# A change to a kernel

A Trainium2 kernel in Tile. Each change is traced through the code before it is run; then its result is given, and at the end why.

## The inputs

From the reference program:

~~~python
D_MODEL = 2048
BATCH = 1
SEQ = 256
DEPTH = 1
DEC_BATCH = 8
DEC_SEQ = 1
PAST_LEN = 2048
PAGE_SIZE = 128
N_HEADS = 32
N_KV_HEADS = 8
HEAD_DIM = D_MODEL // N_HEADS
GQA_GROUP = N_HEADS // N_KV_HEADS
WINDOW = 128
ROPE_THETA = 10000.0
ATTN_WIDTH = N_HEADS * HEAD_DIM
KV_WIDTH = N_KV_HEADS * HEAD_DIM
SSM_EXPAND = 2
D_INNER = SSM_EXPAND * D_MODEL
SSM_HEAD_DIM = 64
N_SSM_HEADS = D_INNER // SSM_HEAD_DIM
D_STATE = 128
N_SSM_GROUPS = 8
HEADS_PER_GROUP = N_SSM_HEADS // N_SSM_GROUPS
CONV_W = 4
CONV_DIM = D_INNER + 2 * N_SSM_GROUPS * D_STATE
CHUNK = 128
N_BRANCH = 2
D_FF = 256 * (-(-8 * D_MODEL // (3 * 256)))
EPS = 1e-6
SPLITS = (ATTN_WIDTH,
          ATTN_WIDTH + KV_WIDTH,
          ATTN_WIDTH + 2 * KV_WIDTH,
          ATTN_WIDTH + 2 * KV_WIDTH + D_INNER,
          ATTN_WIDTH + 2 * KV_WIDTH + D_INNER + CONV_DIM,
          ATTN_WIDTH + 2 * KV_WIDTH + D_INNER + CONV_DIM + N_SSM_HEADS)
kernel_name = 'hybrid_ssd_swa_sink_step'
~~~

The reference program's inputs, by name, type and shape:

~~~text
x_prompt: float32 [1, 256, 2048]
x_sample: float32 [8, 1, 2048]
cache_win_k: float32 [1, 8, 128, 8, 64]
cache_win_v: float32 [1, 8, 128, 8, 64]
state_conv: float32 [1, 8, 3, 6144]
state_ssm: float32 [1, 8, 64, 64, 128]
norm_mix_pre: float32 [1, 2048]
norm_mix_post: float32 [1, 2048]
w_in: float32 [1, 2048, 17472]
attn_sinks: float32 [1, 32]
w_attn_branch: float32 [1, 2048, 2048]
conv_w: float32 [1, 4, 6144]
conv_b: float32 [1, 6144]
dt_bias: float32 [1, 64]
a_log: float32 [1, 64]
d_skip: float32 [1, 64]
ssm_norm: float32 [1, 4096]
w_ssm_branch: float32 [1, 4096, 2048]
w_out: float32 [1, 2048, 2048]
norm_ffn_pre: float32 [1, 2048]
norm_ffn_post: float32 [1, 2048]
w_gate_up: float32 [1, 2048, 11264]
w_down: float32 [1, 5632, 2048]
~~~

## The kernel

This version passes the check below. Parts that the changes do not touch are left out, as marked.

~~~python
import concourse.bass as bass
import concourse.tile as tile
from concourse import mybir
F32 = mybir.dt.float32
F32R = mybir.dt.float32r
I32 = mybir.dt.int32
AF = mybir.ActivationFunctionType
ALU = mybir.AluOpType
P = 128
NP = 256
NS = 8
T = NP + NS
D = 2048
DFF = 5632
NH = 64
EPS = 1e-6
NEG = -1e30
C_K, C_V, C_Z, C_X, C_B, C_C, C_DT = 2048, 2560, 3072, 7168, 11264, 12288, 13312
C_GA, C_GS = 13376, 15424
CONST = [("ident", 128), ("cos", 264), ("sin", 264), ("mask", 384), ("tri", 128),
         ("ones", 128), ("ma", 4), ("selp", 32), ("mq", 4), ("selc", 32), ("dup", 128)]
COFF, _o = {}, 0
# ... lines 23 to 25 left out
NCONST = _o
def build(tc, I, O, wbufs=(3, 4, 4), gbufs=5, sbufs=((3,), (1,), (3,)), woff=0, aux="gpsimd", rr=1.4, pr=1.2, su=2, sr=1.0, hb=5, xbb=2, x0g=(0, 1, 2, 3), x0st="sync"):
    nc = tc.nc
    V, S, G, PE = nc.vector, nc.scalar, nc.gpsimd, nc.tensor
    dma, st = nc.sync.dma_start, nc.gpsimd.dma_start
    ld = getattr(nc, aux).dma_start
    def pool(name, bufs=1, side="left", **kw):
        return tc.alloc_tile_pool(name=name, bufs=bufs, side=side, reuse_waits="tile", **kw)
    gp = tc.alloc_tile_pool(name="gpsum", bufs=1, space=bass.MemoryType.PSUM)
    pp = [None, 0]
    def psum_phase(k):
        if pp[0] is not None:
            pp[0].release()
        pp[0] = tc.alloc_tile_pool(name=f"psum{k}", bufs=1, space=bass.MemoryType.PSUM, reuse_waits="tile")
        pp[1] = k
    cp = pool("const")
    wp = pool("weights")
    _n = [0]
    def uid(s):
        _n[0] += 1
        return f"{s}_{_n[0]}"
    def gps():
        return gp.tile([P, 512], F32, name=uid("g"), tag="g", bufs=gbufs)
    def sps(k=0):
        n = sbufs[pp[1]]
        k = min(k, len(n) - 1)
        return pp[0].tile([P, 512], F32, name=uid("s"), tag=f"s{k}", bufs=n[k])
    def pair():
        return pp[0].tile([P, 2, 512], F32, name=uid("w"), tag="w", bufs=1)
    psum_phase(0)
    def til(pl, shape, tag, bufs=1, dt=F32):
        return pl.tile(shape, dt, name=uid(tag), tag=tag, bufs=bufs)
    ident = til(cp, [P, P], "ident")
# ... lines 59 to 62 left out
    def con(n):
        o, w = COFF[n]
        return cst[:, o - P:o - P + w]
    cosT, sinT, maskc, tri, ones = (con(n) for n in ("cos", "sin", "mask", "tri", "ones"))
    def fr(ap):
        return ap.bitcast(F32)
    def split(src, hi, lo, scale=None, E=None):
        if scale is None:
            a = S.copy(hi, src)
            return a, (E or V).tensor_tensor(lo, src, fr(hi), ALU.subtract)
        else:
            S.mul(hi, src, scale)
            V.scalar_tensor_tensor(lo, src, scale, fr(hi), ALU.mult, ALU.subtract)
    def rsqrt(pl, srcs, npart, n, scale, eps, tag, out=None, post=None):
        x = til(pl, [P, n], tag + "x")
        h = til(pl, [P, n], tag + "h")
        y = til(pl, [P, n], tag + "y") if out is None else out
        t = til(pl, [P, n], tag + "t")
        if len(srcs) > 1:
            V.memset(x, 1.0)
        for d, src in srcs:
            V.tensor_scalar(d(x), src, scale, eps, ALU.mult, ALU.add)
        x, h, y, t = (a[:npart] for a in (x, h, y, t))
        V.tensor_scalar(y.bitcast(I32), x.bitcast(I32), -0.5, float(0x5F3759DF), ALU.mult, ALU.add)
        V.tensor_scalar(h, x, -0.5, None, ALU.mult)
        for k in range(3):
            V.tensor_tensor(t, y, y, ALU.mult)
            V.tensor_tensor(t, t, h, ALU.mult)
            if k == 2 and post is not None:
                V.tensor_tensor(y, y, post, ALU.mult)
            V.scalar_tensor_tensor(y, t, 1.5, y, ALU.add, ALU.mult)
        return y
    def root(pl, tag, ps, n, scale, add):
        x, e, h, y, t = (til(pl, [P, n], tag + k) for k in "xehyt")
        if isinstance(add, float):
            V.tensor_scalar(e, ps[:, 0:n], scale, add, ALU.mult, ALU.add)
        else:
            V.scalar_tensor_tensor(e, ps[:, 0:n], scale, add, ALU.mult, ALU.add)
        V.scalar_tensor_tensor(x, ps[:, 16:16 + n], scale, e, ALU.mult, ALU.add)
# ... lines 102 to 106 left out
        V.scalar_tensor_tensor(y, t, 1.5, y, ALU.add, ALU.mult)
        return y, sq_
    def chunks(pl, nm, n):
        r = [], []
        for c in range(n):
            for a, x in zip(r, "HL"):
                a.append(til(pl, [P, T], f"{nm}{x}{c}", 1, F32R))
        return r
    side = []
    mm0 = []
    last = [None]
    def tick():
        for e in list(side):
            e[2] += e[1]
            while e[2] >= 1:
                e[2] -= 1
                try:
                    next(e[0])
                except StopIteration:
                    side.remove(e)
                    break
    def drain(g=None):
        for e in list(side):
            if g is None or e[0] is g:
                for _ in e[0]:
                    pass
                side.remove(e)
    def gemm(W, segs, nk, X, perm_heads=False, perm_rows=False, behind=None):
        XH, XL = X
        w = sum(n for _, n in segs)
        nch = w // P
        ps = [gps() for _ in range(nch)]
        for g0 in range(0, nk, 4):
            raw = til(wp, [P, 4, 512], "raw", wbufs[0])
            with tc.high_priority(offset=woff):
                o = 0
                for c0, n in segs:
                    src = W[g0 * P:(g0 + 4) * P, c0:c0 + n]
                    if perm_rows:
                        for j in range(2):
                            dma(raw[64 * j:64 * j + 64, :, o:o + n],
                                src[256 * j:256 * j + 256].rearrange("(i d) n -> d i n", d=64))
                    else:
                        last[0] = dma(raw[:, :, o:o + n], src.rearrange("(k p) n -> p k n", p=P))
                    o += n
                hl = []
                for b in range(2):
                    hi = til(wp, [P, 2, 512], "hi", wbufs[1], F32R)
                    lo = til(wp, [P, 2, 512], "lo", wbufs[2], F32R)
                    r = raw[:, 2 * b:2 * b + 2, :w]
                    if perm_heads:
                        for k in range(2):
                            rk = r[:, k].rearrange("p (j i d) -> p j i d", j=2, i=4)
                            hk, lk = (a[:, k].rearrange("p (i j d) -> p j i d", j=2, i=4) for a in (hi, lo))
                            S.copy(hk, rk)
                            V.tensor_tensor(lk, rk, fr(hk), ALU.subtract)
                    elif behind is not None and g0 + 2 * b in behind[0]:
                        with tc.issue_after(behind[0][g0 + 2 * b]):
                            S.copy(hi[:, :, :w], r)
                        with tc.issue_after(behind[1].get(g0 + 2 * b, behind[0][g0 + 2 * b])):
                            V.tensor_tensor(lo[:, :, :w], r, fr(hi[:, :, :w]), ALU.subtract)
                    else:
                        S.copy(hi[:, :, :w], r)
                        V.tensor_tensor(lo[:, :, :w], r, fr(hi[:, :, :w]), ALU.subtract)
                    hl.append((hi, lo))
            for b in range(2):
                hi, lo = hl[b]
                for m in range(nch):
                    for k in range(2):
                        kc = g0 + 2 * b + k
                        wh, wl = (a[:, k, m * P:(m + 1) * P] for a in (hi, lo))
                        f, l = kc == 0, kc == nk - 1
                        ins = PE.matmul(ps[m][:, :T], wh, XH[kc], start=f, stop=False)
                        if behind is not None:
                            mm0.append(ins.ins)
                        PE.matmul(ps[m][:, :T], wh, XL[kc], start=False, stop=False)
                        PE.matmul(ps[m][:, :T], wl, XH[kc], start=False, stop=l)
            tick()
        return ps
    win = I["w_in"]
    dt_ = tc.dram_tile
    xT_d = dt_([16, P, T], F32, name="xT_d")
    acT_d = dt_([2, NH, P], F32, name="acT_d")
    y_d = dt_([32, P, NP], F32, name="y_d")
    ts_d = dt_([16, P, T], F32, name="ts_d")
    ta_d = dt_([16, P, T], F32, name="ta_d")
    m1_d = dt_([16, P, T], F32, name="m1_d")
    h_d = dt_([NP, D], F32, name="h_d")
    rsg_d = dt_([16, P], F32, name="rsg_d")
    vn_d = dt_([NS, 512], F32, name="vn_d")
    XHp = pool("xhat", side="right")
    XH, XL = chunks(XHp, "X", 16)
    SR = pool("srec")
    ZS = til(SR, [P, NS, 32], "ZS")
    S6 = til(SR, [P, NS, 48], "S6")
    s6t = til(SR, [P, NS, 48], "s6t")
    RSp = pool("rsamp")
    RS = til(RSp, [P, 4, NS, 48], "RS")
    A0 = pool("a0")
    wz = til(A0, [P, NP], "wz")
    G.memset(wz, 0.0)
    xts = [til(A0, [P, D], f"xt{t}") for t in range(3)]
    N1 = til(A0, [P, P], "N1")
    XC = 1024
    for t in range(2):
        for c0 in range(0, D, XC):
            dma(xts[t][:, c0:c0 + XC], I["x_prompt"][t * P:t * P + P, c0:c0 + XC])
    S.dma_start(xts[2][:NS], I["x_sample"])
    S.dma_start(ident, I["consts"][:, 0:P])
    S.dma_start(N1[0:16], I["norm_mix_pre"].rearrange("(c p) -> c p", p=P))
    VR = til(A0, [P, P], "VR")
    for i, n in enumerate(("norm_mix_post", "norm_ffn_pre", "norm_ffn_post")):
        ld(VR[16 * i:16 * i + 16], I[n].rearrange("(c p) -> c p", p=P))
    VW = til(A0, [P, 5, P], "VW")
    ld(VW[0:48, 0:4, :], I["conv_w"].rearrange("k (c p) -> c k p", p=P))
    ld(VW[0:48, 4, :], I["conv_b"].rearrange("(c p) -> c p", p=P))
    VS = til(A0, [P, P], "VS")
    ld(VS[0:32], I["ssm_norm"].rearrange("(c p) -> c p", p=P))
    DS = til(A0, [P, 2], "DS")
    ld(DS[32:64], I["d_skip"].rearrange("(c h) -> c h", h=2))
    hv = til(cp, [P, 2], "hv")
    ld(hv[0:64, 0:1], I["dt_bias"].unsqueeze(1))
    ld(hv[0:64, 1:2], I["a_log"].unsqueeze(1))
    w_pre = til(cp, [P, 16], "w_pre")
    vecs = til(cp, [P, 48], "vecs")
# ... lines 232 to 238 left out
    XR = til(A0, [P, 16, T], "XR")
    xrs = [XR[:, c, :] for c in range(16)]
    sq = til(A0, [P, D], "sq")
    sv2 = til(A0, [P, XC], "sv2")
    V.memset(ss, 1.0)
    ET = mybir.EngineType
    with tc.manual_schedule(engines={ET.PE, ET.Activation, ET.DVE}):
        pw = sps()
        def busy(n):
            for _ in range(n):
                PE.matmul(pw[:, 0:NP], wz[:, 0:P], wz, start=True, stop=True)
        def turn(t, k):
            ps = gps()
            for c in range(4 * k, 4 * k + 4):
                PE.transpose(ps[:, (c % 4) * P:(c % 4 + 1) * P], xts[t][:, c * P:(c + 1) * P], ident)
            return XR[:, 4 * k:4 * k + 4, t * P:(t + 1) * P], ps[:, :].rearrange("p (c n) -> p c n", c=4)
        busy(7)
        S.activation(sq[:NS], xts[2][:NS], AF.Square, accum_out=ss[:NS, 2:3])
        for h in range(2):
            S.activation(sq[:, h * XC:h * XC + XC], xts[0][:, h * XC:h * XC + XC], AF.Square, accum_out=s4[:, h:h + 1])
            for k in (2 * h, 2 * h + 1):
                V.tensor_copy(*turn(0, k))
        pn = sps()
        PE.transpose(pn[:, 0:16], N1[:16], ident[:16, :16])
        for c in range(16):
            PE.transpose(pn[:, 128 + 8 * c:136 + 8 * c], xts[2][:NS, c * P:(c + 1) * P], ident[:NS, :NS])
        S.activation(sq[:, :XC], xts[1][:, :XC], AF.Square, accum_out=s4[:, 2:3])
        S.copy(w_pre, pn[:, 0:16])
        S.copy(XR[:, :, NP:T], pn[:, 128:256].rearrange("p (c n) -> p c n", c=16))
# ... lines 268 to 274 left out
        busy(3)
        rs = rsqrt(cp, [(lambda a: a, ss)], P, 3, 1.0 / D, EPS, "rx")
        rbx = gps()
        for t, n in enumerate((P, P, NS)):
            PE.transpose(rbx[:, t * P:t * P + n], rs[:n, t:t + 1].broadcast_to([n, P]), ident[:n, :n])
        busy(2)
        rbx = rbx[:, :T]
    for c in range(0, 16, 4):
        st(xT_d[c:c + 4].rearrange("c p t -> p c t"), XR[:, c:c + 4, :])
    first = {0: xr_end.ins}, {}
    for c in range(16):
        xf = til(A0, [P, T], "xf", 3)
        V.scalar_tensor_tensor(xf, xrs[c], w_pre[:, c:c + 1], rbx, ALU.mult, ALU.mult)
        a, b = split(xf, XH[c], XL[c])
        first[0][c + 1] = a.ins
        first[1][c - 1] = b.ins
    pss0 = gemm(win, [(C_B, 512)], 16, (XH, XL), behind=first)
    dma(cst, I["consts"][:, P:])
    V.tensor_copy(VS[32:64].rearrange("c (h p) -> c h p", h=2), DS[32:64].unsqueeze(2).broadcast_to([32, 2, 64]))
    ps = sps()
    with tc.issue_after(mm0[16]):
        for k in range(5):
            PE.transpose(ps[:, 48 * k:48 * k + 48], VW[:48, k, :], ident[:48, :48])
# ... lines 298 to 301 left out
    ps = sps()
    with tc.issue_after(mm0[16]):
        PE.transpose(ps[:, 0:48], VR[:48], ident[:48, :48])
    V.tensor_copy(vecs, ps[:, 0:48])
    A0.release()
    X = (XH, XL)
    MS = til(cp, [P, 2, 8], "MS")
    A2 = pool("a2")
    CPk = til(A2, [P, 3, 48], "CPk")
    def conv(ps, cid, dst):
        R = til(A2, [P, 3 + NP], "R", 3)
        u = til(A2, [P, NP], "u", 3)
        th = til(A2, [P, NP], "th", 2)
        G.memset(R[:, 0:3], 0.0)
        S.copy(R[:, 3:], ps[:, :NP])
        S.copy(RS[:, 3, :, cid], ps[:, NP:T])
        G.tensor_copy(CPk[:, :, cid], R[:, NP:NP + 3])
        S.activation(u, R[:, 0:NP], AF.Identity, bias=cbh[:, cid:cid + 1], scale=cw[:, 0, cid:cid + 1])
        for k in range(1, 4):
            V.scalar_tensor_tensor(u, R[:, k:k + NP], cw[:, k, cid:cid + 1], u, ALU.mult, ALU.add)
        S.activation(th, u, AF.Tanh)
        V.scalar_tensor_tensor(dst, th, 1.0, u, ALU.add, ALU.mult)
    def decays():
        dtT = til(cp, [P, T], "dtT")
        daS = til(cp, [P, 2 * NS], "daS")
        tokm = til(cp, [P, 2, NH], "dtk")
        ac = til(cp, [P, 2, NH], "ac")
        DF = til(cp, [P, 2, NH], "DF")
        dc1 = til(cp, [P, 32], "dc1")
        psd = gemm(win, [(C_DT, P)], 16, X)[0]
        h_ = slice(0, NH)
        d1, d2, d3 = (til(A2, [P, 1024], "y1", 3) for _ in range(3))
        u, e, s, z, q, dA = (a[h_, T * i:T * i + T] for a in (d1, d2) for i in range(3))
        V.tensor_scalar(u, psd[h_, :T], hv[h_, 0:1], None, ALU.add)
        V.scalar_tensor_tensor(e, u, -1.0, u, ALU.mult, ALU.max)
        S.activation(e, e, AF.Exp, scale=-1.0)
        V.tensor_scalar(s, e, 2.0, None, ALU.add)
        V.reciprocal(s, s)
        V.tensor_tensor(s, s, e, ALU.mult)
        V.tensor_tensor(z, s, s, ALU.mult)
        V.tensor_scalar(q, z, 1.0 / 17, None, ALU.mult)
        for k in (15, 13, 11, 9, 7, 5, 3):
            V.scalar_tensor_tensor(q, q, 1.0 / k, z, ALU.add, ALU.mult)
        V.scalar_tensor_tensor(q, q, 1.0, s, ALU.add, ALU.mult)
        V.tensor_scalar(q, q, 2.0, None, ALU.mult)
        V.scalar_tensor_tensor(dtT[h_], u, 0.0, q, ALU.max, ALU.add)
        na = til(cp, [P, 1], "na")
        S.activation(na[h_], hv[h_, 1:2], AF.Exp)
        V.tensor_scalar(na[h_], na[h_], -1.0, None, ALU.mult)
        V.tensor_scalar(dA, dtT[h_], na[h_], None, ALU.mult)
        V.tensor_copy(daS[h_, 0:NS], dtT[h_, NP:T])
        S.activation(daS[h_, NS:2 * NS], dA[:, NP:T], AF.Exp)
        ps = sps()
        for c in range(2):
            PE.transpose(ps[:, c * 64:c * 64 + 64], dtT[h_, c * P:(c + 1) * P], ident[h_, h_])
            PE.transpose(ps[:, 128 + c * 64:192 + c * 64], dA[:, c * P:(c + 1) * P], ident[h_, h_])
        PE.matmul(ps[:, 256:256 + 2 * NS], con("dup")[h_], daS[h_], start=True, stop=True)
        dak, tot, act = (d3[:, i:i + w].rearrange("p (c h) -> p c h", c=2) for i, w in ((0, 128), (128, 128), (256, 256)))
        dcol = til(cp, [P, 2 * NS], "dcol")
        V.tensor_copy(tokm.rearrange("p c h -> p (c h)"), ps[:, 0:128])
        V.tensor_copy(d3[:, 0:128], ps[:, 128:256])
        V.tensor_copy(dcol, ps[:, 256:256 + 2 * NS])
        ps = sps()
        for c in range(2):
            PE.matmul(ps[:, c * 64:c * 64 + 64], tri, dak[:, c, :], start=True, stop=True)
            PE.matmul(ps[:, 128 + c * 64:192 + c * 64], ones, dak[:, c, :], start=True, stop=True)
            PE.matmul(ps[h_, 256 + c * P:256 + (c + 1) * P], dak[:, c, :], tri, start=True, stop=True)
        V.tensor_copy(ac.rearrange("p c h -> p (c h)"), ps[:, 0:128])
        V.tensor_copy(d3[:, 128:256], ps[:, 128:256])
        V.tensor_copy(d3[h_, 256:512], ps[h_, 256:512])
        for c in range(2):
            st(acT_d[c], act[h_, c, :])
        V.tensor_tensor(DF[:, 0, :], tot[:, 0, :], ac[:, 0, :], ALU.subtract)
        V.tensor_tensor(DF[:, 1, :], tot[:, 1, :], ac[:, 1, :], ALU.subtract)
        S.activation(DF, DF, AF.Exp)
        V.tensor_tensor(DF, DF, tokm, ALU.mult)
        for j in range(2):
            jj = slice(64 * j, 64 * j + 64)
            S.activation(dc1[jj], tot[jj, 1, :].rearrange("p (q j) -> p j q", j=2)[:, j], AF.Exp)
        return dtT, tokm, ac, DF, dcol, dc1
    def conv_states():
        scv = I["state_conv"].rearrange("b k (c p) -> c (b k) p", p=P)
        for b0 in range(0, 24, 8):
            stl = til(A2, [P, 8, P], "sqg", 1)
            dma(stl[:48], scv[:, b0:b0 + 8])
            ps = sps()
            for r in range(8):
                PE.transpose(ps[:, r * 48:r * 48 + 48], stl[:48, r, :], ident[:48, :48])
            for r in range(8):
                b, k = divmod(b0 + r, 3)
                S.copy(RS[:, k, b, :], ps[:, r * 48:r * 48 + 48])
    BC = {}
    for g in range(8):
        if g % 4 == 0:
            for nm, c0 in (("B", C_B), ("C", C_C)):
                pss = pss0 if g == 0 and nm == "B" else gemm(win, [(c0 + g * P, 512)], 16, X)
                for i in range(4):
                    cid = (c0 - C_X) // P + g + i
                    t = til(A2, [P, NP], "bc" + nm, 5)
                    conv(pss[i], cid, t)
                    BC[nm, g + i] = t
                if g == 0 and nm == "B":
                    dtT, tokm, ac, DF, dcol, dc1 = decays()
        if g == 1:
            conv_states()
        xs = til(A2, [P, 4, NP], "xs", 2)
        for i, ps in enumerate(gemm(win, [(C_X + g * 512, 512)], 16, X)):
            conv(ps, 4 * g + i, xs[:, i, :])
        Bt, Ct = BC["B", g], BC["C", g]
        pA = sps()
        for c in range(2):
            PE.transpose(pA[:, c * P:(c + 1) * P], Bt[:, c * P:(c + 1) * P], ident)
        for c in range(2):
            PE.matmul(pA[:, NP + c * P:NP + (c + 1) * P], Bt[:, c * P:(c + 1) * P], Ct[:, c * P:(c + 1) * P], start=True, stop=True)
        Bk = til(A2, [P, 2, P], "Bk", 2)
        S.copy(Bk.rearrange("p c n -> p (c n)"), pA[:, 0:NP])
        cbm = til(A2, [P, 2, P], "cbm", 2)
        V.tensor_tensor(cbm, pA[:, NP:].rearrange("p (c l) -> p c l", c=2), tri.unsqueeze(1).broadcast_to([P, 2, P]), ALU.mult)
        hs = slice(8 * g, 8 * g + 8)
        Xf = []
        for c in range(2):
            px = sps()
            for i in range(4):
                PE.transpose(px[:, i * P:(i + 1) * P], xs[:, i, c * P:(c + 1) * P], ident)
            for j, f in enumerate((tokm[:, c, hs], DF[:, c, hs])):
                xv = til(A2, [P, 8, 64], f"X{c}{j}", 2)
                V.tensor_tensor(xv, px[:, :].rearrange("p (r d) -> p r d", r=8), f.unsqueeze(2).broadcast_to([P, 8, 64]), ALU.mult)
                Xf.append(xv)
        X0, Xd0, X1, Xd1 = Xf
        flat = lambda a: a.rearrange("p r d -> p (r d)")
        ph = sps()
        PE.matmul(ph[:, :], Bk[:, 0, :], flat(Xd0), start=True, stop=True)
        hp = til(A2, [P, 512], "hp", 1)
        S.copy(hp, ph[:, :])
        pl = sps()
        for i in range(4):
            PE.matmul(pl[:, i * P:(i + 1) * P], flat(Xd1)[:, i * P:(i + 1) * P], Bk[:, 1, :], start=True, stop=True)
        hl = til(A2, [P, 4, P], "hl", 1)
        S.copy(hl.rearrange("p q n -> p (q n)"), pl[:, :])
        pt = sps()
        for i in range(4):
            PE.transpose(pt[:, i * P:(i + 1) * P], hp[:, i * P:(i + 1) * P], ident)
        for i in range(4):
            V.scalar_tensor_tensor(hl[:, i, :], pt[:, i * P:(i + 1) * P], dc1[:, 4 * g + i:4 * g + i + 1], hl[:, i, :], ALU.mult, ALU.add)
        st(O["ssm_prompt"][g * 512:(g + 1) * 512, :].rearrange("(q p) n -> p q n", p=P), hl)
        Ms = []
        for c in range(2):
            bc = til(A2, [P, 8, P], "bc", 2)
            ld(bc, acT_d[c, hs, :].partition_broadcast(P))
            if c == 1:
                ce = til(A2, [P, 8, P], "ce", 1)
                S.activation(ce, bc, AF.Exp)
                V.tensor_tensor(ce, ce, Ct[:, P:NP].unsqueeze(1).broadcast_to([P, 8, P]), ALU.mult)
            for r in range(8):
                V.tensor_scalar(bc[:, r, :], bc[:, r, :], ac[:, c, 8 * g + r:8 * g + r + 1], 0.0, ALU.subtract, ALU.min)
            S.activation(bc, bc, AF.Exp)
            V.tensor_tensor(bc, bc, cbm[:, c, :].unsqueeze(1).broadcast_to([P, 8, P]), ALU.mult)
            Ms.append(bc)
        y1 = til(A2, [P, 4, NP], "y1", 3)
        for q2 in range(2):
            py = sps()
            for qq in range(2):
                rj = [(4 * q2 + 2 * qq + j, slice(64 * j, 64 * j + 64)) for j in range(2)]
                s0, s1 = slice(qq * NP, qq * NP + P), slice(qq * NP + P, (qq + 1) * NP)
                for r, jj in rj:
                    PE.matmul(py[jj, s0], X0[:, r, :], Ms[0][:, r, :], start=True, stop=True)
                for r, jj in rj:
                    PE.matmul(py[jj, s1], hp[:, r * 64:r * 64 + 64], ce[:, r, :], start=True, stop=False)
                for r, jj in rj:
                    PE.matmul(py[jj, s1], X1[:, r, :], Ms[1][:, r, :], start=False, stop=True)
            for qq in range(2):
                i = 2 * q2 + qq
                V.scalar_tensor_tensor(y1[:, i, :], xs[:, i, :], dsk[:, 4 * g + i:4 * g + i + 1], py[:, qq * NP:(qq + 1) * NP], ALU.mult, ALU.add)
        sz = til(A2, [P, 4, NP], "sz", 1)
        for i, ps in enumerate(gemm(win, [(C_Z + g * 512, 512)], 16, X)):
            th = til(A2, [P, NP], "th", 2)
            S.activation(th, ps[:, :NP], AF.Tanh, scale=0.5)
            V.scalar_tensor_tensor(sz[:, i, :], th, 1.0, ps[:, :NP], ALU.add, ALU.mult)
            S.copy(ZS[:, :, 4 * g + i], ps[:, NP:T])
        V.tensor_tensor(y1, y1, sz, ALU.mult)
        st(y_d[4 * g:4 * g + 4].rearrange("c p t -> p c t"), y1)
        sq = til(A2, [P, 4, NP], "sqg", 1)
        S.activation(sq, y1, AF.Square)
        V.tensor_tensor(sq[:, 0:2, :], sq[:, 0:2, :], sq[:, 2:4, :], ALU.add)
        V.tensor_tensor(sq[:, 0, :], sq[:, 0, :], sq[:, 1, :], ALU.add)
        pm = sps()
        for c in range(2):
            PE.matmul(pm[:, c:c + 1], sq[:, 0, c * P:(c + 1) * P], ones[:, 0:1], start=True, stop=True)
        V.tensor_copy(MS[:, :, g], pm[:, 0:2])
    rsg = rsqrt(cp, [(lambda a: a, MS.rearrange("p t g -> p (t g)"))], P, 16, 1.0 / 512, 4 * EPS, "rsg")
    ps = sps()
    PE.transpose(ps[:16, 0:P], rsg, ident)
    rgt = til(A2, [P, P], "rgt")
    V.tensor_copy(rgt[:16], ps[:16, 0:P])
    st(rsg_d, rgt[:16])
    ps = sps()
    for k in range(3):
        PE.transpose(ps[:48, k * P:(k + 1) * P], CPk[:, k, :], ident)
    cpo = til(A2, [P, 3, P], "cpo")
    S.copy(cpo[:48].rearrange("p k f -> p (k f)"), ps[:48, :384])
    st(O["conv_prompt"].rearrange("k (c p) -> c k p", p=P), cpo[:48])
    cso = til(A2, [P, NS, P], "sqg")
    for b0 in (0, 4):
        ps = sps()
        for b in range(4):
            PE.transpose(ps[:48, b * P:(b + 1) * P], RS[:, 3, b0 + b, :], ident)
        S.copy(cso[:48, b0:b0 + 4, :].rearrange("p k f -> p (k f)"), ps[:48, :])
    st(O["conv_sample"][:, 2].rearrange("b (c p) -> c b p", p=P), cso[:48])
    A2.release()
    cwb = lambda k: cw[:, k, :].unsqueeze(1).broadcast_to([P, NS, 48])
    V.tensor_tensor(S6, RS[:, 0], cwb(0), ALU.mult)
    V.tensor_tensor(S6, S6, cbh.unsqueeze(1).broadcast_to([P, NS, 48]), ALU.add)
    for k in range(1, 4):
        V.tensor_tensor(s6t, RS[:, k], cwb(k), ALU.mult)
        V.tensor_tensor(S6, S6, s6t, ALU.add)
    S.activation(s6t, S6, AF.Tanh)
# ... lines 518 to 522 left out
    AF_ = [AFb[:, c, :] for c in range(16)]
    A4 = pool("attn_k")
    SA = pool("attn_s")
    SRC = pool("srec2")
    AT = pool("attn_t")
    YS = til(SR, [P, NS, 32], "YS")
    def recur():
        for b in range(NS):
# ... lines 531 to 544 left out
            for s4 in range(8):
# ... lines 546 to 551 left out
                V.scalar_tensor_tensor(h0, h0, dcol[:, NS + b:NS + b + 1], xb, ALU.mult, ALU.add)
                st(hv_out[:, psl], h0)
                for p in range(4):
                    j = xb[:, p, :]
# ... lines 556 to 565 left out
        S.activation(yst, ZS, AF.Tanh, scale=0.5)
# ... lines 567 to 571 left out
        ps = sps()
        PE.matmul(ps[:64, 0:1], msq.rearrange("p b g -> p (b g)"), ones[:, 0:1], start=True, stop=True)
        mss = til(SR, [P, 1], "mss")
        V.tensor_copy(mss[:64], ps[:64, 0:1])
        rss = rsqrt(SR, [(lambda a: a[:64], mss[:64])], 64, 1, 1.0 / 512, 4 * EPS, "rss")
        ps = sps()
        PE.matmul(ps[:, 0:64], rss.broadcast_to([64, P]), ident[:64, :64], start=True, stop=True)
# ... lines 579 to 581 left out
    RSB = til(cp, [P, NS, 8], "RSB")
    side.append([recur(), rr, 0.0])
    def rope(pss, dsts):
        rs_ = []
        for ps in pss:
            r = til(AT, [P, T], "rin", 3)
            S.copy(r, ps[:, :T])
            rs_.append(r)
        for r, dst in zip(rs_, dsts):
            w = til(AT, [P, T], "rsw", 2)
# ... lines 592 to 603 left out
    kT = [til(A4, [P, T], f"kT{c}") for c in range(4)]
    rope(gemm(win, [(C_K, 512)], 16, X), kT)
    for c in range(4):
        G.tensor_copy(kNew[:, :, c], kT[c][:, NP:T])
    vT = []
    for ps in gemm(win, [(C_V, 512)], 16, X):
        t = til(AT, [P, T], "qt", 16)
        S.copy(t, ps[:, :T])
        vT.append(t)
    Vk = til(AT, [P, 2, 512], "Vk")
    pw = pair()
# ... lines 615 to 618 left out
    V.tensor_copy(Vk[:, 1, :], pw[:, 1, :])
    st(O["win_v_prompt"], Vk[:, 1, :])
    pw = pair()
    for c in range(4):
# ... lines 623 to 626 left out
    S.copy(kv1, pw[:, 0, :])
    st(O["win_k_prompt"], kv1)
    t = til(SA, [P, 512], "kr", 3)
    S.copy(t[:NS], pw[:NS, 1, :])
    st(O["win_k_sample"][:, 127, :], t[:NS])
    ps = sps()
    for c in range(4):
        PE.transpose(ps[:NS, c * P:(c + 1) * P], vT[c][:, NP:T], ident)
    t = til(SA, [P, 512], "kr", 3)
    S.copy(t[:NS], ps[:NS, :])
    st(O["win_v_sample"][:, 127, :], t[:NS])
    st(vn_d, t[:NS])
    QB = til(A4, [P, NS, 4, 8], "QB")
    G.memset(QB, 0.0)
    sinkv = sinkb.rearrange("p (c j i) -> p c i j", c=4, j=2)
    def att_scores(c, i, qt):
        rm = til(AT, [P, 2, 2], "rm", 3)
        pw = pair()
        pS = [pw[:, 0], pw[:, 1]]
        jj = [slice(64 * j, 64 * j + 64) for j in range(2)]
        for j in range(2):
            PE.matmul(pS[j][:, P:384], qt[jj[j], P:NP], kT[c][jj[j], 0:NP], start=True, stop=True)
        for j in range(2):
            PE.matmul(pS[j][:, 0:P], qt[jj[j], 0:P], kT[c][jj[j], 0:P], start=True, stop=True)
        Sm = [til(AT, [P, 384], "sm", 4) for _ in range(2)]
        for j in range(2):
            for b, (a0, a1) in enumerate(((0, P), (P, 384))):
                V.tensor_tensor_reduce(Sm[j][:, a0:a1], pS[j][:, a0:a1], maskc[:, a0:a1], 1.0, -3e38, ALU.add, ALU.max, rm[:, j, b:b + 1])
        return c, i, rm, Sm
    def att_softmax(c, i, rm, Sm):
        sk = sinkv[:, c, i, :].unsqueeze(2).broadcast_to([P, 2, 2])
        nm = til(AT, [P, 2, 2], "nm", 2)
        esk = til(AT, [P, 2, 2], "esk", 2)
        den = til(AT, [P, 2, 2], "den", 2)
        V.scalar_tensor_tensor(nm, rm, 0.125, sk, ALU.mult, ALU.max)
        V.tensor_scalar(nm, nm, -1.0, None, ALU.mult)
        V.tensor_tensor(esk, nm, sk, ALU.add)
        S.activation(esk, esk, AF.Exp)
        for j in range(2):
            for b, (a0, a1) in enumerate(((0, P), (P, 384))):
                S.activation(Sm[j][:, a0:a1], Sm[j][:, a0:a1], AF.Exp, bias=nm[:, j, b:b + 1], scale=0.125, accum_out=den[:, j, b:b + 1])
        V.tensor_tensor(den, den, esk, ALU.add)
        V.reciprocal(den, den)
# ... lines 670 to 672 left out
    def att_values(c, i, rm, Sm):
        jj = [slice(64 * j, 64 * j + 64) for j in range(2)]
        pw = pair()
        for j in range(2):
            for b in range(3):
                PE.transpose(pw[:, j, b * P:(b + 1) * P], Sm[j][:, b * P:(b + 1) * P], ident)
        pT = [til(AT, [P, 384], "pt", 4) for _ in range(2)]
        V.tensor_copy(pT[0], pw[:, 0, :384])
        S.copy(pT[1], pw[:, 1, :384])
        vc = [slice(c * P + 64 * j, c * P + 64 * j + 64) for j in range(2)]
        for q, k, f, l in ((0, 0, True, True), (1, 0, True, False), (1, 1, False, True)):
            for j in range(2):
                PE.matmul(pw[jj[j], q, 384:512], Vk[:, k, vc[j]], pT[j][:, (q + k) * P:(q + k + 1) * P], start=f, stop=l)
        S.copy(AF_[4 * c + i][:, 0:NP].rearrange("p (q l) -> p q l", q=2), pw[:, :, 384:512])
    steps = []
    def prompt_attention():
        cur = None
        for n in range(17):
            nxt = att_scores(*steps[n]) if n < 16 else None
            if cur:
                att_softmax(*cur)
                yield
                att_values(*cur)
            cur = nxt
            yield
    def sample_attention():
        QP = til(SB, [P, 4, 4, 32], "QP")
        G.memset(QP, 0.0)
        for b4 in range(2):
            Vb = []
            G.tensor_copy(QP[:, :, :, 0:8], QB[:, 4 * b4:4 * b4 + 4])
            for bb in range(4):
                vb = til(SB, [P, 512], "vb", 4)
                ld(vb, I["cache_win_v"][4 * b4 + bb])
                ld(vb[0:1, :], vn_d[4 * b4 + bb:4 * b4 + bb + 1])
                Vb.append(vb)
            pS = sps(1)
            for bb in range(4):
# ... lines 711 to 737 left out
            for bb in range(4):
                PE.transpose(ps[:, bb * P:(bb + 1) * P], pe[:, bb, :], ident)
            pt = til(SB, [P, 4, 4, 8], "spt", 1)
            V.tensor_copy(pt, ps[:, :].rearrange("p (b c r) -> p b c r", b=4, c=4)[:, :, :, 0:8])
            po = sps(1)
            for bb in range(4):
                PE.matmul(po[32 * bb:32 * bb + 32, :], pt[:, bb].rearrange("p c r -> p (c r)"), Vb[bb], start=True, stop=True)
            pc = til(SB, [P, 512], "pc", 1)
            S.copy(pc, po[:, :])
# ... lines 747 to 750 left out
            for c in range(4):
                pv = ps[:, c * P:(c + 1) * P].rearrange("p (b c j i) -> p c j i b", b=4, c=4, j=2)[:, c]
                for j in range(2):
                    jj = slice(64 * j, 64 * j + 64)
                    (S.copy if j else V.tensor_copy)(AFb[jj, 4 * c:4 * c + 4, NP + 4 * b4:NP + 4 * b4 + 4], pv[jj, j])
            yield
    for c in range(4):
        pss = gemm(win, [(512 * c, 512)], 16, X, perm_heads=True)
        qts = [til(AT, [P, T], "qt", 16) for _ in pss]
        rope(pss, qts)
        for i, qt in enumerate(qts):
            for j in range(2):
                G.tensor_copy(QB[64 * j:64 * j + 64, :, c, 4 * j + i], qt[64 * j:64 * j + 64, NP:T])
            steps.append((c, i, qt))
        if c == 0:
            side.append([prompt_attention(), pr, 0.0])
    for dst, c0 in ((ts_d, C_GS), (ta_d, C_GA)):
        for u4 in range(4):
            for i, ps in enumerate(gemm(win, [(c0 + 512 * u4, 512)], 16, X)):
                t = til(SA, [P, T], "tg", 2)
                S.activation(t, ps[:, :T], AF.Tanh, scale=0.5)
                dma(dst[4 * u4 + i], t)
    drain()
    AT.release()
# ... lines 775 to 777 left out
    YP = pool("yp", side="right")
    YH, YL = chunks(YP, "Y", 32)
    DP = pool("dproj", side="right")
    for g in range(8):
        y4 = til(DP, [P, 4, T], "y4", 2)
        dma(y4[:, :, :NP], y_d[4 * g:4 * g + 4].rearrange("c p t -> p c t"))
        G.tensor_copy(y4[:, :, NP:T], YSc[:, :, 4 * g:4 * g + 4].rearrange("p b c -> p c b"))
        rb = til(DP, [P, T], "rb", 2)
        dma(rb[:, :NP].rearrange("p (t k) -> p t k", t=2), rsg_d.rearrange("(t g) k -> g t k", t=2)[g].partition_broadcast(P))
        G.tensor_copy(rb[:, NP:T], RSB[:, :, g])
        for i in range(4):
# ... lines 789 to 791 left out
    SB = pool("attn_w")
    side.append([sample_attention(), sr, 0.0])
    for u4 in range(4):
        for i, ps in enumerate(gemm(I["w_ssm_branch"], [(512 * u4, 512)], 32, (YH, YL))):
            m = 4 * u4 + i
            t = til(DP, [P, T], "ts", 3)
            ld(t, ts_d[m])
            V.scalar_tensor_tensor(t, t, 1.0, ps[:, :T], ALU.add, ALU.mult)
            st(m1_d[m], t)
        if u4 == 2:
            drain()
# ... lines 803 to 805 left out
            AO = pool("attn_o")
            AH, AL = chunks(AO, "A", 16)
# ... lines 808 to 811 left out
    MP = pool("merged", side="right")
    MH, ML = chunks(MP, "M", 16)
    DP = pool("dproj2")
    for u4 in range(4):
        for i, ps in enumerate(gemm(I["w_attn_branch"], [(512 * u4, 512)], 16, (AH, AL), perm_rows=True)):
            m = 4 * u4 + i
            t = til(DP, [P, T], "ts", 3)
# ... lines 819 to 828 left out
    HP = pool("hp")
    HH, HL = chunks(HP, "H", 16)
    rb2 = til(HP, [P, T], "rb2")
    FT = pool("ft")
    EP = pool("ep")
    MW = til(EP, [P, 16, T], "mw")
    XO = til(EP, [P, 16, T], "xo")
    for m in range(0, 16, 4):
        ld(XO[:, m:m + 4], xT_d[m:m + 4].rearrange("c p t -> p c t"))
    def sumsq(pst, a, o):
        for t in range(2):
            PE.matmul(pst[:, o + t:o + t + 1], a[:, t * P:(t + 1) * P], ones[:, 0:1], start=True, stop=True)
        return PE.matmul(pst[:, o + 2:o + 2 + NS], ones, a[:, NP:T], start=True, stop=True)
    def last4(pl, pss, acc, put):
        qs = [til(pl, [P, T], "sqe", 4) for _ in range(4)]
        for i, ps in enumerate(pss):
            S.activation(qs[i], ps[:, :T], AF.Square)
            if i < 3:
                V.tensor_tensor(acc, acc, qs[i], ALU.add)
            if i == 0:
                put(0)
        for i in range(1, 4):
            put(i)
        sumsq(pst, acc, 0)
        return sumsq(pst, qs[3], 16)
    def spin(after, n):
        for _ in range(n):
            with tc.issue_after(after.ins):
                after = PE.matmul(pz[:, 0:T], ident, cosT, start=True, stop=True)
        return after
    sa = til(EP, [P, T], "sa")
    pst = sps()
    for u4 in range(3):
        for i, ps in enumerate(gemm(I["w_out"], [(512 * u4, 512)], 16, (MH, ML))):
            m = 4 * u4 + i
            q = sa if m == 0 else til(EP, [P, T], "sqe", 4)
# ... lines 865 to 872 left out
        ins = last4(EP, pss, sa, lambda i: S.mul(MW[:, 12 + i], pss[i][:, :T], w_post[:, 12 + i:13 + i]))
        pz = sps()
        ins = spin(ins, 3)
# ... lines 876 to 881 left out
        ins = PE.matmul(rb1[:, NP:T], ident, r1[:, 2:2 + NS], start=True, stop=True)
# ... lines 883 to 897 left out
    def gate(u4, behind=None):
        sgs = []
        for ps in gemm(I["w_gate_up"], [(512 * u4, 512)], 16, (HH, HL), behind=behind):
            sg = til(FT, [P, T], "sg", 8)
            if u4 > 1:
                V.tensor_tensor(sg, ps[:, :T], rb2, ALU.mult)
                S.activation(sg, sg, AF.Silu)
            else:
                S.copy(sg, ps[:, :T])
            sgs.append(sg)
        return sgs
# ... lines 909 to 953 left out
    FP = pool("fp", side="right")
    FH, FL = chunks(FP, "F", 44)
    def keep(b):
        with tc.issue_after(last[0].ins):
            for on, inn in (("win_k_sample", "cache_win_k"), ("win_v_sample", "cache_win_v")):
                dma(O[on][b, 0:127].rearrange("w f -> (w f)").rearrange("(a f) -> a f", a=16),
                    I[inn][b, 1:128].rearrange("w f -> (w f)").rearrange("(a f) -> a f", a=16))
            dma(O["conv_sample"][b, 0:2].rearrange("k (c f) -> (k c) f", f=768),
                I["state_conv"][b, 1:3].rearrange("k (c f) -> (k c) f", f=768))
# ... lines 963 to 973 left out
    GP = pool("gp")
    ft = til(GP, [P, 2, D], "ftok")
    sf = til(GP, [P, T], "sf")
    fs = til(GP, [P, 16, NS], "fs")
# ... lines 978 to 1043 left out
_INS = ["x_prompt", "x_sample", "cache_win_k", "cache_win_v", "state_conv", "state_ssm", "norm_mix_pre",
        "norm_mix_post", "w_in", "attn_sinks", "w_attn_branch", "conv_w", "conv_b", "dt_bias", "a_log", "d_skip",
        "ssm_norm", "w_ssm_branch", "w_out", "norm_ffn_pre", "norm_ffn_post", "w_gate_up", "w_down"]
_VIEW = {"x_prompt": (256, 2048), "x_sample": (8, 2048), "cache_win_k": (8, 128, 512), "cache_win_v": (8, 128, 512),
         "state_conv": (8, 3, 6144), "state_ssm": (8, 4096, 128)}
_OUTS = [("y_prompt", (256, 2048), (1, 256, 2048)), ("y_sample", (8, 2048), (8, 1, 2048)),
# ... lines 1050 to 1077 left out
def arrays_of(inputs):
    import numpy as np
    arrays = {}
    for n in _INS:
        a = np.ascontiguousarray(inputs[n])
        if n in _VIEW:
            a = a.reshape(_VIEW[n])
        else:
            a = a.reshape(a.shape[1:])
        arrays[n] = np.ascontiguousarray(a)
    arrays["consts"] = consts()
    return arrays
def kernel(**inputs):
    import concourse.bacc as bacc
    from concourse.bass_utils import run_bass_kernel_spmd
    nc = bacc.Bacc("TRN2", target_bir_lowering=False, num_devices=1)
    arrays = arrays_of(inputs)
    I = {n: nc.dram_tensor(f"in_{n}", a.shape, F32, kind="ExternalInput").ap() for n, a in arrays.items()}
    O = {n: nc.dram_tensor(f"out_{n}", s, F32, kind="ExternalOutput").ap() for n, s, _ in _OUTS}
    with tile.TileContext(nc, schedule_with_timeline_sim=True) as tc:
        build(tc, I, O)
    r = run_bass_kernel_spmd(nc, [{f"in_{n}": a for n, a in arrays.items()}], core_ids=[0])
    return tuple(r.results[0][f"out_{n}"].reshape(s) for n, _, s in _OUTS)
~~~

## The check

Each version is built for the chip and then run in the instruction-level simulator with its race detector on. The run must end, and the outputs must be finite and agree with the reference within bounds. A version can fail by a data race, a semaphore race, a deadlock, NaN or inf, wrong values, a read of memory that it has not written, or a refusal by the build. The simulator fills memory that was never written with NaN and refuses most reads of bytes that still belong to an earlier tile. Tile gives a tile its slot at its first write; tiles of one tag take their slots in the order in which the code first writes them, while other ready work may be reordered; a deadlock over slots is found when the kernel is built.

## Change 1, to the kernel above

~~~diff
--- before.py
+++ after.py
@@ -183,6 +183,14 @@
                         PE.matmul(ps[m][:, :T], wl, XH[kc], start=False, stop=l)
             tick()
         return ps
+    def run(fs, last=None):
+        for f in fs:
+            if last is None:
+                last = f()
+            else:
+                with tc.issue_after(last.ins):
+                    last = f()
+        return last
     win = I["w_in"]
     dt_ = tc.dram_tile
     xT_d = dt_([16, P, T], F32, name="xT_d")
@@ -328,11 +336,23 @@
         ac = til(cp, [P, 2, NH], "ac")
         DF = til(cp, [P, 2, NH], "DF")
         dc1 = til(cp, [P, 32], "dc1")
-        psd = gemm(win, [(C_DT, P)], 16, X)[0]
+        psd = gps()
         h_ = slice(0, NH)
+        for g0 in range(0, 16, 4):
+            raw = til(wp, [P, 4, 512], "raw", wbufs[0])
+            hl = til(wp, [P, 2, 512], "hi", wbufs[1], F32R).rearrange("p a (b n) -> p (a b) n", b=2)
+            with tc.high_priority(offset=woff):
+                dma(raw[:, :, 0:P], win[g0 * P:(g0 + 4) * P, C_DT:C_DT + P].rearrange("(k p) n -> p k n", p=P))
+                S.copy(hl[:, :, 0:NH], raw[:, :, 0:NH])
+                V.tensor_tensor(hl[:, :, NH:P], raw[:, :, 0:NH], fr(hl[:, :, 0:NH]), ALU.subtract)
+            for k in range(4):
+                for x in range(2):
+                    PE.matmul(psd[:, :T], hl[:, k, 0:P], X[x][g0 + k], start=g0 + k + x == 0, stop=g0 + k + x == 16)
+            tick()
         d1, d2, d3 = (til(A2, [P, 1024], "y1", 3) for _ in range(3))
         u, e, s, z, q, dA = (a[h_, T * i:T * i + T] for a in (d1, d2) for i in range(3))
-        V.tensor_scalar(u, psd[h_, :T], hv[h_, 0:1], None, ALU.add)
+        S.copy(e, psd[NH:P, :T])
+        V.scalar_tensor_tensor(u, psd[h_, :T], hv[h_, 0:1], e, ALU.add, ALU.add)
         V.scalar_tensor_tensor(e, u, -1.0, u, ALU.mult, ALU.max)
         S.activation(e, e, AF.Exp, scale=-1.0)
         V.tensor_scalar(s, e, 2.0, None, ALU.add)
@@ -391,6 +411,7 @@
                 b, k = divmod(b0 + r, 3)
                 S.copy(RS[:, k, b, :], ps[:, r * 48:r * 48 + 48])
     BC = {}
+    late = [None]
     for g in range(8):
         if g % 4 == 0:
             for nm, c0 in (("B", C_B), ("C", C_C)):
@@ -400,7 +421,7 @@
                     t = til(A2, [P, NP], "bc" + nm, 5)
                     conv(pss[i], cid, t)
                     BC[nm, g + i] = t
-                if g == 0 and nm == "B":
+                if g == 0 and nm == "C":
                     dtT, tokm, ac, DF, dcol, dc1 = decays()
         if g == 1:
             conv_states()
@@ -419,31 +440,27 @@
         V.tensor_tensor(cbm, pA[:, NP:].rearrange("p (c l) -> p c l", c=2), tri.unsqueeze(1).broadcast_to([P, 2, P]), ALU.mult)
         hs = slice(8 * g, 8 * g + 8)
         Xf = []
+        pxs = [sps(), sps()]
+        run([lambda c=c, i=i: PE.transpose(pxs[c][:, i * P:(i + 1) * P], xs[:, i, c * P:(c + 1) * P], ident)
+             for c in range(2) for i in (3, 0, 1, 2)])
         for c in range(2):
-            px = sps()
-            for i in range(4):
-                PE.transpose(px[:, i * P:(i + 1) * P], xs[:, i, c * P:(c + 1) * P], ident)
+            px = pxs[c]
             for j, f in enumerate((tokm[:, c, hs], DF[:, c, hs])):
                 xv = til(A2, [P, 8, 64], f"X{c}{j}", 2)
                 V.tensor_tensor(xv, px[:, :].rearrange("p (r d) -> p r d", r=8), f.unsqueeze(2).broadcast_to([P, 8, 64]), ALU.mult)
                 Xf.append(xv)
         X0, Xd0, X1, Xd1 = Xf
         flat = lambda a: a.rearrange("p r d -> p (r d)")
-        ph = sps()
-        PE.matmul(ph[:, :], Bk[:, 0, :], flat(Xd0), start=True, stop=True)
+        ph, pl = sps(), sps()
+        fs = [lambda i=i: PE.matmul(pl[:, i * P:(i + 1) * P], flat(Xd1)[:, i * P:(i + 1) * P], Bk[:, 1, :], start=True, stop=True) for i in range(4)]
+        fs.insert(1, lambda: PE.matmul(ph[:, :], Bk[:, 0, :], flat(Xd0), start=True, stop=True))
+        last_ = run(fs)
+        if late[0]:
+            late[0](last_)
         hp = til(A2, [P, 512], "hp", 1)
         S.copy(hp, ph[:, :])
-        pl = sps()
-        for i in range(4):
-            PE.matmul(pl[:, i * P:(i + 1) * P], flat(Xd1)[:, i * P:(i + 1) * P], Bk[:, 1, :], start=True, stop=True)
         hl = til(A2, [P, 4, P], "hl", 1)
         S.copy(hl.rearrange("p q n -> p (q n)"), pl[:, :])
-        pt = sps()
-        for i in range(4):
-            PE.transpose(pt[:, i * P:(i + 1) * P], hp[:, i * P:(i + 1) * P], ident)
-        for i in range(4):
-            V.scalar_tensor_tensor(hl[:, i, :], pt[:, i * P:(i + 1) * P], dc1[:, 4 * g + i:4 * g + i + 1], hl[:, i, :], ALU.mult, ALU.add)
-        st(O["ssm_prompt"][g * 512:(g + 1) * 512, :].rearrange("(q p) n -> p q n", p=P), hl)
         Ms = []
         for c in range(2):
             bc = til(A2, [P, 8, P], "bc", 2)
@@ -458,20 +475,27 @@
             V.tensor_tensor(bc, bc, cbm[:, c, :].unsqueeze(1).broadcast_to([P, 8, P]), ALU.mult)
             Ms.append(bc)
         y1 = til(A2, [P, 4, NP], "y1", 3)
+        last_ = None
         for q2 in range(2):
             py = sps()
+            fs = []
             for qq in range(2):
                 rj = [(4 * q2 + 2 * qq + j, slice(64 * j, 64 * j + 64)) for j in range(2)]
                 s0, s1 = slice(qq * NP, qq * NP + P), slice(qq * NP + P, (qq + 1) * NP)
-                for r, jj in rj:
-                    PE.matmul(py[jj, s0], X0[:, r, :], Ms[0][:, r, :], start=True, stop=True)
-                for r, jj in rj:
-                    PE.matmul(py[jj, s1], hp[:, r * 64:r * 64 + 64], ce[:, r, :], start=True, stop=False)
-                for r, jj in rj:
-                    PE.matmul(py[jj, s1], X1[:, r, :], Ms[1][:, r, :], start=False, stop=True)
+                for d, L_, R_, f, l in ((s1, lambda r: X1[:, r, :], lambda r: Ms[1][:, r, :], True, False),
+                                        (s1, lambda r: hp[:, r * 64:r * 64 + 64], lambda r: ce[:, r, :], False, True),
+                                        (s0, lambda r: X0[:, r, :], lambda r: Ms[0][:, r, :], True, True)):
+                    for r, jj in rj:
+                        fs.append(lambda d=d, L_=L_, R_=R_, f=f, l=l, r=r, jj=jj, py=py: PE.matmul(py[jj, d], L_(r), R_(r), start=f, stop=l))
+            last_ = run(fs, last_)
             for qq in range(2):
                 i = 2 * q2 + qq
                 V.scalar_tensor_tensor(y1[:, i, :], xs[:, i, :], dsk[:, 4 * g + i:4 * g + i + 1], py[:, qq * NP:(qq + 1) * NP], ALU.mult, ALU.add)
+        pt = sps()
+        run([lambda i=i: PE.transpose(pt[:, i * P:(i + 1) * P], hp[:, i * P:(i + 1) * P], ident) for i in range(4)], last_)
+        for i in range(4):
+            V.scalar_tensor_tensor(hl[:, i, :], pt[:, i * P:(i + 1) * P], dc1[:, 4 * g + i:4 * g + i + 1], hl[:, i, :], ALU.mult, ALU.add)
+        st(O["ssm_prompt"][g * 512:(g + 1) * 512, :].rearrange("(q p) n -> p q n", p=P), hl)
         sz = til(A2, [P, 4, NP], "sz", 1)
         for i, ps in enumerate(gemm(win, [(C_Z + g * 512, 512)], 16, X)):
             th = til(A2, [P, NP], "th", 2)
@@ -484,10 +508,12 @@
         S.activation(sq, y1, AF.Square)
         V.tensor_tensor(sq[:, 0:2, :], sq[:, 0:2, :], sq[:, 2:4, :], ALU.add)
         V.tensor_tensor(sq[:, 0, :], sq[:, 0, :], sq[:, 1, :], ALU.add)
-        pm = sps()
-        for c in range(2):
-            PE.matmul(pm[:, c:c + 1], sq[:, 0, c * P:(c + 1) * P], ones[:, 0:1], start=True, stop=True)
-        V.tensor_copy(MS[:, :, g], pm[:, 0:2])
+        def sums(last, g=g, sq=sq):
+            pm = sps()
+            run([lambda c=c: PE.matmul(pm[:, c:c + 1], sq[:, 0, c * P:(c + 1) * P], ones[:, 0:1], start=True, stop=True) for c in range(2)], last)
+            V.tensor_copy(MS[:, :, g], pm[:, 0:2])
+        late[0] = sums
+    late[0](None)
     rsg = rsqrt(cp, [(lambda a: a, MS.rearrange("p t g -> p (t g)"))], P, 16, 1.0 / 512, 4 * EPS, "rsg")
     ps = sps()
     PE.transpose(ps[:16, 0:P], rsg, ident)
~~~

### Trace

1. The diff, hunk by hunk.
 - `run` is new: it chains callables, each inside `tc.issue_after(last.ins)`.
 - `decays`: `gemm` for the dt columns is replaced by a loop using tags "raw" and "hi" and one gps bank `psd`. Hi parts sit in columns 0:64 and lo parts in 64:128. `psd[NH:P]` is copied to `e` and added.
 - `late = [None]` is new, and `decays()` moves from after "B" to after "C" at g = 0.
 - `px` becomes `pxs`, two s0 tiles with chained transposes.
 - `ph` and `pl` are issued as one chain: pl0, ph, pl1, pl2, pl3. Then `late[0](last_)` runs. The `pt` block leaves this place.
 - `py` matmuls are reordered and chained, and `pt` follows them.
 - The `pm` matmuls and the `MS` copy go into `sums`, kept in `late[0]` and called in the next trip of g. A final `late[0](None)` follows the loop.

2. dt loop, shapes. "hi" is [128, 2, 512]; the rearrange gives [128, 4, 256]. `S.copy(hl[:, :, 0:NH], ...)` writes columns 0:64 and `V.tensor_tensor(hl[:, :, NH:P], ...)` writes 64:128. The matmul reads `hl[:, k, 0:P]`, so all 128 columns were written. Columns 128:256 stay unwritten and are never read. The DMA covers win columns 13312 to 13439, the same range as the removed `segs`; only 64 of them are used.

3. dt loop, flags. `start=g0 + k + x == 0` holds only for g0=0, k=0, x=0. A middle trip, g0=4, k=1, x=0, gives 5, neither flag. `stop` at 16 needs g0=12, k=3, x=1, the last matmul; no earlier trip reaches 16. One group covers the bank on all four quadrants, so the accumulation is whole. Rows 0:64 hold hi·X and rows 64:128 hold lo·X, with lo·XL now included as a small extra term. Adding the halves gives the product.

4. Is `S.copy(e, psd[NH:P, :T])` legal? Source and destination both have 64 partitions, starting at 64 and 0; ScalarE may read PSUM, and `e` is fp32 SBUF. The next line takes `psd[h_]` from PSUM and `e` from SBUF: one PSUM tensor input, as the Trainium skill's PSUM page allows for VectorE. `u` is columns 0:264 of d1 and `e` 264:528, disjoint. `e` is written before its read, then rewritten after the read, all on dependencies Tile tracks.

5. Does moving `decays` leave a name read too early? `tokm`, `DF`, `ac` and `dc1` are first used after `xs` in g = 0, which follows the nm loop. The C convs use only `cw`, `cbh`, `RS` and `CPk`. Nothing is read ahead of its binding.

6. `pxs`, `ph`, `pl` against the three s0 slots of phase 0, `sbufs[0] = (3,)`. First-write order in one trip: pA, px0, px1, pl, ph, pm (from g = 1), py0, py1, pt. pl takes pA's slot after the `Bk` and `cbm` reads; ph takes px0's after `X0` and `Xd0`; pm takes px1's after `X1` and `Xd1`. Those readers are on ScalarE and VectorE and wait on no later PSUM tile. Within these lines the rotation moves on.

7. `py` flags. For qq = 0: X1 into s1 with start=True, hp into s1 with stop=True, then X0 into s0 with start=True. The skill's PSUM page says the start flag clears the written bits of the whole bank on the touched quadrants, not the data. The s1 group has already finished when s0 starts, and j = 0 and 1 lie in different quadrants. The chain fixes that issue order, and matmuls complete in program order. No partial sum is lost. Lambda defaults bind d, L_, R_, r, jj and py, and `Ms`, `hp`, `ce` are called within the same trip.

8. `pt` after `py`: hp and hl (one buffer each) live longer, until the transposes and the store of the same trip. The next trip's `S.copy(hp, ph)` comes later and waits only for those. No loop arises.

9. `sums` holds `sq` past its trip. Question: who else wants its slot before `sums` runs? `sq = til(A2, [P, 4, NP], "sqg", 1)` has one buffer. `conv_states` also takes `stl = til(A2, [P, 8, P], "sqg", 1)`, and `if g == 1: conv_states()` stands before the xs gemm of trip 1, while `late[0](last_)` stands after the pl/ph chain of trip 1.
 - Trip 0: sq(0) takes the single sqg slot; its last reader, the pm matmul, is not yet issued. `late[0]` holds it.
 - Trip 1, first: stl(0) wants the sqg slot. It must wait until sq(0) has been read by pm.
 - Trip 1, later: pm's matmuls are written after pl3 of trip 1.

10. Could the scheduler bring pm forward to free the slot? pm is an s0 tile. In the code's order of first writes the s0 tiles run: three `ps` of `conv_states`, pA(1), px0(1), px1(1), pl(1), ph(1), pm(0). Tiles of one tag are first written in code order, so pm waits behind the first `ps` of `conv_states`. That `ps` is first written by `PE.transpose(ps[...], stl[:48, r, :], ...)`, which needs the DMA into stl, which needs the slot of sq(0).
 - The cycle: stl waits for sq(0) to be released; sq(0) waits for pm; pm waits for its turn in s0 behind `ps`; `ps` waits for stl.
 - pm also carries `issue_after` on pl3 of trip 1, and pl comes after `ps` in the same tag, so the loop closes a second way.
 Before the change pm stood in trip 0, ahead of `conv_states`, and sq(0) was free by then.

11. The remaining trips. At g = 2 to 7, sq(g) is written after `sums` of g-1 in the code, so the sqg slot frees in time. After the loop `late[0](None)` precedes `cso`, also tag "sqg", so that one closes. Only g = 1 is affected.

12. Weighing. The dt packing, flags and reordered chains close. The slot cycle at g = 1 depends on tag order and a single buffer, not on timing, so it is met on every schedule, and at build time. If the builder handed the slot over early, the late read of sq would instead meet stl's bytes, a less likely form. Forecast: the build should find a deadlock over the "sqg" slot.

Verdict before the run: it deadlocks (chance of passing: 4 in 100).

### Result

The version deadlocked.

~~~text
DeadlockException: Deadlock detected!
Tile bc_429_2767 (needed by I-2768, InstDMACopy from kernel.py::467) is waiting for a slot of tag 'bc' of pool 'a2' (bufs=2); all of that tag's slots are held by bc_341_2109, bc_342_2121.
Tile sqg_284_1721 (needed by I-1722, InstDMACopy from kernel.py::406) is waiting for a slot of tag 'sqg' of pool 'a2' (bufs=1); all of that tag's slots are held by sqg_283_1717.
Tile R_500_3370 (needed by I-3373, InstMemset from kernel.py::323) is waiting for a slot of tag 'R' of pool 'a2' (bufs=3); all of that tag's slots are held by R_491_3331, R_494_3344, R_497_3357.
Tile th_463_3080 (needed by I-3081, InstActivation from kernel.py::502) is waiting for a slot of tag 'th' of pool 'a2' (bufs=2); all of that tag's slots are held by th_461_3072, th_462_3076.
Tile sz_436_2835 (needed by I-3074, InstTensorScalarPtr from kernel.py::503) is waiting for a slot of tag 'sz' of pool 'a2' (bufs=1); all of that tag's slots are held by sz_348_2177.
Tile g_468_3096 (needed by I-3115, InstMatmult from kernel.py::179) is waiting for a slot of tag 'g' of pool 'gpsum' (bufs=5); all of that tag's slots are held by g_437_2836, g_438_2837, g_439_2838, g_440_2839, g_467_3095.
Tile hi_482_3217 (needed by I-3219, InstTensorCopy from kernel.py::169) is waiting for a slot of tag 'hi' of pool 'weights' (bufs=4); all of that tag's slots are held by hi_472_3101, hi_474_3105, hi_477_3159, hi_479_3163.
Tile raw_534_3556 (needed by I-3557, InstDMACopy from kernel.py::150) is waiting for a slot of tag 'raw' of pool 'weights' (bufs=3); all of that tag's slots are held by raw_481_3215, raw_486_3273, raw_529_3498.
If the tiles on a line above must be live at the same time, raise bufs= for their tag or give some of them another tag.
  line 1123, in kernel: with tile.TileContext(nc, schedule_with_timeline_sim=True) as tc:
~~~

## Trying a fix

Steps 9 and 10 found this. In the message, sqg_284_1721 is the first stl of conv_states, and sqg_283_1717 is sq of trip 0, held for the deferred pm. The repair must issue sums(0) before conv_states; moving that call adds no buffer.

~~~diff
--- before.py
+++ after.py
@@ -424,6 +424,4 @@
                 if g == 0 and nm == "C":
                     dtT, tokm, ac, DF, dcol, dc1 = decays()
-        if g == 1:
-            conv_states()
         xs = til(A2, [P, 4, NP], "xs", 2)
         for i, ps in enumerate(gemm(win, [(C_X + g * 512, 512)], 16, X)):
@@ -462,4 +460,6 @@
         hl = til(A2, [P, 4, P], "hl", 1)
         S.copy(hl.rearrange("p q n -> p (q n)"), pl[:, :])
+        if g == 1:
+            conv_states()
         Ms = []
         for c in range(2):
~~~

In trip 1, pm is now written before the first conv_states ps, so sq(0) is freed before stl needs its slot. The three ps tiles follow pm in tag s0; pl, ph and pm have readers that need none of them. The sq tile of trip 1 follows all stl tiles, and RS[:, 0:3] is read only after the loop. No space is added. A second fault, such as wrong values in the dt packing, could still show, but the printed lines give no sign of one. Chance of passing: 90 in 100.

The patched version passed the check.

The run confirms that the moved call ends the slot cycle at g = 1 and that the change's other hunks pass together; the patched version was not run on a chip. The patch cures the fault and gives up `conv_states` ahead of trip 1's chain. "The repair must issue sums(0) before conv_states" is too strong: a second `sqg` buffer or another tag for `stl` would also break the cycle, at 4 KiB per partition, untested.

## Why change 1 failed

The deciding rule is that tiles of one tag are first written in code order, each waiting for a free slot. It is stated with the check, and no skill page is needed for it. Before the change, `pm` was written in trip 0, ahead of `conv_states`, so the one `sqg` buffer was free when `stl` asked for it.

On a chip. The build stops while the instructions are being ordered, so no program exists and nothing reaches a chip.

The trace in hindsight. The forecast was right, and by the cause that the message reports. Steps 9 and 10 decided it, and they hold. Step 12's remark about a slot handed over early was a guess; the build stopped instead, so that form did not arise. The patched version keeps the packed dt loop, the `py` chains and `sums`, so its pass settles for the simulator the doubts closed in steps 2 to 8. The trace named no second fault, and the run showed none.

To carry over. When the last reader of a tile is deferred into a later loop trip, list every other tile of its tag first written in between. Where the tag has no spare buffer for them, check whether the deferred reader must itself come after one of them, through a data dependency, another tag's first-write order or an `issue_after` edge.
